# A change to a kernel

A Trainium2 kernel in raw Bass. Each change is traced through the code before it is run; then its result is given, and at the end why.

## The inputs

From the reference program:

~~~python
D_MODEL = 1024
BATCH = 1
SEQ = 256
DEPTH = 2
N_A = DEPTH // 2
N_B = DEPTH - N_A
N_DENSE = (DEPTH + 1) // 2
N_MOE = DEPTH // 2
HEAD_DIM = 128
N_HEADS_A = D_MODEL // HEAD_DIM
N_KV_HEADS_A = 2
GROUP_A = N_HEADS_A // N_KV_HEADS_A
N_IDX_HEADS = 8
IDX_DIM = 64
MAX_TOPK = 256
N_HEADS_B = D_MODEL // HEAD_DIM
ROPE_THETA = 500000.0
ROT_FRAC = 4
Q_BLOCK = 128
NORM_EPS = 1e-6
D_FF = 2816
N_EXPERTS = 8
TOP_K_EXPERTS = 2
A_Q = N_HEADS_A * HEAD_DIM
A_K = N_KV_HEADS_A * HEAD_DIM
A_V = N_KV_HEADS_A * HEAD_DIM
A_QI = N_IDX_HEADS * IDX_DIM
A_KI = IDX_DIM
A_WI = N_IDX_HEADS
A_IN = A_Q + A_K + A_V + A_QI + A_KI + A_WI
A_SPLITS = (A_Q, A_Q + A_K, A_Q + A_K + A_V, A_Q + A_K + A_V + A_QI, A_Q + A_K + A_V + A_QI + A_KI)
KV_B = 2 * N_HEADS_B * HEAD_DIM
kernel_name = "yoco_dsa_stickbreaking_moe_block"
_drawn_inputs = setup_inputs
def setup_inputs(seed: int = 0) -> dict:
    key = jax.random.key(seed)
    ks = iter(jax.random.split(key, 32))
    def w(shape, fan_in):
        return jax.random.normal(next(ks), shape, jnp.float32) * (fan_in ** -0.5)
    def gain(shape):
        return 1.0 + 0.02 * jax.random.normal(next(ks), shape, jnp.float32)
    return {
        "x": jax.random.normal(next(ks), (BATCH, SEQ, D_MODEL), jnp.float32),
        "a_norm_w": gain((N_A, D_MODEL)),
        "a_w_in": w((N_A, D_MODEL, A_IN), D_MODEL),
        "a_q_norm_w": gain((N_A, HEAD_DIM)),
        "a_k_norm_w": gain((N_A, HEAD_DIM)),
        "a_w_out": w((N_A, A_Q, D_MODEL), A_Q),
        "kv_norm_w": gain((D_MODEL,)),
        "kv_w": w((D_MODEL, KV_B), D_MODEL),
        "b_norm_w": gain((N_B, D_MODEL)),
        "b_w_q": w((N_B, D_MODEL, N_HEADS_B * HEAD_DIM), D_MODEL),
        "b_w_out": w((N_B, N_HEADS_B * HEAD_DIM, D_MODEL), N_HEADS_B * HEAD_DIM),
        "ffn_norm_w": gain((DEPTH, D_MODEL)),
        "dense_w_gate_up": w((N_DENSE, D_MODEL, 2 * D_FF), D_MODEL),
        "dense_w_down": w((N_DENSE, D_FF, D_MODEL), D_FF),
        "moe_router_w": w((N_MOE, D_MODEL, N_EXPERTS), D_MODEL),
        "moe_w_gate_up": w((N_MOE, N_EXPERTS, D_MODEL, 2 * D_FF), D_MODEL),
        "moe_w_down": w((N_MOE, N_EXPERTS, D_FF, D_MODEL), D_FF),
    }
def setup_inputs(seed=0):
    import zlib
    import numpy as np
    out = dict(_drawn_inputs(seed))
    spreads = {}
    factors = {'a_q_norm_w': 3.475, 'a_k_norm_w': 3.697, 'kv_norm_w': 2.736, 'b_norm_w': 3.362}
    for name, (base, spread) in spreads.items():
        noise = np.random.default_rng([zlib.crc32(name.encode()), seed]).standard_normal(out[name].shape)
        drawn = base * np.exp(spread * noise) if base else spread * noise
        out[name] = __import__('jax').numpy.asarray(drawn.astype(out[name].dtype))
    for name, factor in factors.items():
        out[name] = (out[name] * factor).astype(out[name].dtype)
    return out
~~~

## The kernel

This version passes the check below. Parts that the changes do not touch are left out, as marked.

~~~python
import concourse.bass as bass
from concourse import mybir
from concourse.alu_op_type import AluOpType as ALU
from contextlib import ExitStack
P = 128
TOK = 256
NT = TOK // P
DM = 1024
KD = DM // P
HD = 128
NH = 8
NKV = 2
GROUP = NH // NKV
IH, ID = 8, 64
A_IN = 2120
C_K, C_V, C_QI, C_KI, C_WI = 1024, 1280, 1536, 2048, 2112
TOPK = 64
# ... lines 18 to 23 stand in the diff
JOBS = NEXP * CHUNKS
RING = 4
EPS = 1e-6
SCALE = HD ** -0.5
NOT_CAUSAL = -1.0e38
TAKEN = -2.0e38
MASKED = -1.0e30
STRICT_BOUND = 2.0 ** 100
NO_SLOT = -1.0e4
# ... lines 33 to 38 left out
T_IN, T_OUT, T_DENSE = 0, 5, 7
T_BQ, T_BK, T_BV, T_BO = T_DENSE + STEPS, T_DENSE + STEPS + 2, T_DENSE + STEPS + 4, T_DENSE + STEPS + 6
T_MOE = T_BO + 2
E_COLS = (1536, 1280)
# ... lines 43 to 46 left out
X_PARTS = STEPS
I_COLS, I_HALF = 584, 292
IN_TILES = {2: ((0, 256), (C_K, 256)), 3: ((256, 512),), 4: ((768, 256), (C_V, 256))}
def program(nc, x, a_norm_w, a_w_in, a_q_norm_w, a_k_norm_w, a_w_out, kv_norm_w, kv_w, b_norm_w,
# ... lines 51 to 56 left out
    with ctx:
        def sb(name, shape, dt=f32):
            return ctx.enter_context(nc.sbuf_tensor(name, shape, dt))
        def sem(name):
            return ctx.enter_context(nc.semaphore(name))
        dn_ring = sb("dn_ring", [P, RING, 2048])
        with nc.sbuf_tensor("e_ring", [P, E_RING, 3072], f32) as e_ring:
            pass
        up_ring = sb("up_ring", [P, RING, 4096])
        up_hi = sb("up_hi", [P, 2, 2048], f32r)
        up_lo = sb("up_lo", [P, 2, 2048], f32r)
        with nc.sbuf_tensor("dn_more", [P, 2, 2048], f32) as dn_more:
            pass
        uT_in = dn_more[:, 0, :].rearrange("p (k t) -> p k t", k=KD)
        dn_hi = sb("dn_hi", [P, 2, DM], f32r)
        dn_lo = sb("dn_lo", [P, 2, DM], f32r)
        cst = sb("cst", [P, K_END])
        h = sb("h", [P, NT, DM])
# ... lines 75 to 82 stand in the diff
        work = sb("work", [P, 6 * 384])
        kT_a = sb("kT_a", [P, NKV, TOK])
        norm_rows = sb("norm_rows", [5 * KD, P])
        nw = sb("nw", [P, 5 * KD])
        qk_w = sb("qk_w", [P, 2, HD])
        router = sb("router", [P, KD, NEXP])
        mean_sq = sb("mean_sq", [P, 4, NT, 2])
        rs = sb("rs", [P, 4, NT])
        one_out = sb("one_out", [1, 1])
        qk_rs = sb("qk_rs", [P, NT, NH + NKV])
        q_table = sb("q_table", [P, 4, NT, 16])
        w_idx = sb("w_idx", [P, NT, IH])
        top8 = sb("top8", [P, NT, 8])
        soft = sb("soft", [P, 3, NT * NH])
        rt = sb("rt", [P, 10, NT, NEXP])
        slot_of = sb("slot_of", [P, NT, JOBS + 1])
        gate_of = sb("gate_of", [P, NT, JOBS + 1])
        n_last_job = sb("n_last_job", [P, 1], i32)
        rows_f = sb("rows_f", [P, 8, NT, NEXP])
        rows_i = sb("rows_i", [P, 2, NT], i32)
        tick = sb("tick", [1, 1])[:, :]
        rows_x = sb("rows_x", [P, 2, NT], i32)
        x_rows = nc.dram_tensor("x_rows", (JOBS * SLOTS, DM), f32, kind="Internal").ap()
        y_rows = nc.dram_tensor("y_rows", (JOBS * SLOTS, DM), f32, kind="Internal").ap()
        ident, before, upto = cst[:, K_ID:K_ID + P], cst[:, K_BEFORE:K_BEFORE + P], cst[:, K_UPTO:K_UPTO + P]
# ... lines 108 to 113 left out
        pj_rest = work[:, 0:NT * (A_IN - DM)].rearrange("p (t c) -> p t c", t=NT)
# ... lines 115 to 142 left out
        att = take(3072).rearrange("p (h c) -> p h c", h=NH)
        u_flat = u[:, :, :].rearrange("p t c -> p (t c)")
        def two_heads(v):
            return v.rearrange("p (h c) -> p h c", h=2)
        sp = [two_heads(v) for v in (work[:, 0:768], work[:, 768:1536], work[:, 1536:2304], take(768))]
        minus_ones = take(P)
        not_strict = hid_hi[:, 0:P]
        ident_r = hid_hi[:, P:2 * P]
        d_silu = work[:, 0:1024].rearrange("p (b f c) -> p b f c", b=2, f=2)
# ... lines 152 to 157 stand in the diff
            return (v[:, :].rearrange("p (f c) -> p f c", f=2) for v in (hid_hi, hid_lo))
        m_hid = e_mem[:, 0:1152]
        m_pick = work[:, 1536:1536 + NT * SLOTS].rearrange("p (t c) -> p t c", t=NT)
        m_pickT = work[0:SLOTS, 1792:1792 + TOK]
        q_flat = q_T[:, :, :].rearrange("p h t -> p (h t)")
        h_T = q_T
        route_T = work[:, 0:TOK]
        router_wide = qk_w[:, :, :].rearrange("p a (k e) -> p (a k) e", e=32)
        sum_places = cst[:, K_SUM:K_SUM + NEXP]
        m_y = q_flat[0:SLOTS, 0:DM]
        m_u = q_flat[:, DM:DM + KD * SLOTS]
        m_u_now = work[:, 768:768 + KD * SLOTS]
        m_hT = e_mem[:, 1152:1152 + GROUPS * 1152].rearrange("p (g c) -> p g c", g=GROUPS)
        y_first = u
        m_x = u[:, 0, 0:768]
        m_xT = u[:, 1, 0:768]
        y_second = e_ring[:, E_SLOTS[0], 0:NT * DM].rearrange("p (t c) -> p t c", t=NT)
        with nc.psum_tensor("e_ps", [P, 8, 512], f32) as e_ps:
# ... lines 176 to 181 stand in the diff
        bank = [pair[i // 2][:, 512 * (i % 2):512 * (i % 2) + 512] for i in range(8)]
        ident_in, consts_in, rows_in, qkw_in, router_in = (sem(n) for n in
            ("ident_in", "consts_in", "rows_in", "qkw_in", "router_in"))
        x_in = [sem(f"x_in{t}") for t in range(NT)]
        idx_first = sem("idx_first")
        warm_set, tables_set = sem("warm_set"), sem("tables_set")
        uT_act, uT_dve, in_h, in_l, proj_ps = (sem(n) for n in ("uT_act", "uT_dve", "in_h", "in_l", "proj_ps"))
        up_in = [sem(f"up_in{s}") for s in range(RING)]
        dn_in = [sem(f"dn_in{s}") for s in range(RING)]
        up_h, up_l, up_used = sem("up_h"), sem("up_l"), sem("up_used")
        dn_h, dn_l, dn_used = sem("dn_h"), sem("dn_l"), sem("dn_used")
        router_l = sem("router_l")
        nw_ps, nw_done = sem("nw_ps"), sem("nw_done")
        h_done = sem("h_done")
# ... lines 196 to 201 stand in the diff
        idx_qk, rel_done = sem("idx_qk"), sem("rel_done")
        qk_ms, qk_root, qk_rstd, qk_roped, bias_done = (sem(n) for n in ("qk_ms", "qk_root", "qk_rstd", "qk_roped", "bias_done"))
        qk_T, qk_T_sb = sem("qk_T"), sem("qk_T_sb")
        logits_ps, rowmax_done, exp_done, prob_done = sem("logits_ps"), sem("rowmax_done"), sem("exp_done"), sem("prob_done")
        probT_ps, probT_act, probT_dve = sem("probT_ps"), sem("probT_act"), sem("probT_dve")
        o_ps, o_h, o_l = sem("o_ps"), sem("o_h"), sem("o_l")
        res_ps = sem("res_ps")
        dve_chain = sem("dve_chain")
        silu_done, hid_raw, hid_h, hid_l = sem("silu_done"), sem("hid_raw"), sem("hid_h"), sem("hid_l")
# ... lines 211 to 234 left out
        def up_tile(n, cols=512):
            return up_ring[:, n % RING, 0:KD * cols].rearrange("p (k c) -> p k c", k=KD)
# ... lines 237 to 245 left out
        def ffn_up(s):
            return up_ring[:, s, :].rearrange("p (k g c) -> p k g c", k=KD, g=2)
# ... lines 248 to 251 left out
        def dn_ring_slot(m):
            return (STEPS + expert_dn_slot(m) - 2) % RING
# ... lines 254 to 264 left out
        def up_arrived(n):
            return 16 * sum(2 if T_DENSE <= m < T_DENSE + STEPS or m in (T_IN + 2, T_IN + 4) else 1 for m in range(n % RING, n + 1, RING))
# ... lines 267 to 270 left out
        def job_dn_arrived(m, k):
            before = dn_arrived(max(n for n in range(STEPS) if n % RING == dn_ring_slot(m))) if expert_dn_slot(m) >= 2 else 0
            uses = [expert_dn_slot(j) for j in range(STEPS)]
# ... lines 274 to 276 left out
        def job_free(m, k):
            last_user = m - E_DN_RING if m >= E_DN_RING else max(range(m, STEPS, E_DN_RING)) - STEPS
            return k * (2 * STEPS) + 2 * (STEPS + last_user + 1)
# ... lines 280 to 288 left out
        def job_piece(first, i, p, k):
            return k * (2 * STEPS) + (2 * (first + i) + p)
        def buffer(ring, n, cols):
            return ring[:, n % 2, 0:cols]
# ... lines 293 to 301 left out
        def _(sp):
            for t in range(NT):
                sp.dma_start(h[:, t, :], x[0, P * t:P * t + P, :]).then_inc(x_in[t], 16)
            def columns(n, w, *blocks):
                if n >= RING:
                    sp.wait_ge(*((up_used, 2 * (n - RING + 1)) if n - RING < T_OUT else (up_l, split_end(n - RING))))
                src = w.rearrange("(k p) c -> p k c", p=P)
                cols, at = sum(size for _, size in blocks), 0
                for c0, size in blocks:
                    sp.dma_start(up_tile(n, cols)[:, :, at:at + size], src[:, :, c0:c0 + size]).then_inc(up_in[n % RING], 16)
# ... lines 312 to 327 left out
            for i in range(STEPS + DN_LATE):
                if i < STEPS:
                    n = T_DENSE + i
                    sp.wait_ge(*((up_used, 2 * (n - RING + 1)) if n - RING < T_OUT else (up_l, split_end(n - RING))))
                    for g in range(2):
                        sp.dma_start(ffn_up(n % RING)[:, :, g, :], dup[:, :, g, FSTEP * i:FSTEP * (i + 1)])\
# ... lines 334 to 341 left out
            for first, w, c0 in ((T_BQ, b_w_q[0], 0), (T_BK, kv_w, 0), (T_BV, kv_w, DM), (T_BO, b_w_out[0], 0)):
                for j in range(2):
                    columns(first + j, w, (c0 + 512 * j, 512))
            eup = moe_w_gate_up[0].rearrange("e (k p) (g c) -> e p k g c", p=P, g=2)
            edn = moe_w_down[0].rearrange("e (m p b) n -> e p m (b n)", p=P, b=2)
            def expert_up(i, e):
                g, k, c0 = i // 8, 2 * (i % 4), sum(E_COLS[:i // 8])
                src = eup[bass.ds(e, 1), :, k:k + 2, i % 8 // 4, c0:c0 + E_COLS[g]]
# ... lines 350 to 353 left out
            sp.wait_ge(dn_used, 2 * STEPS)
            expert_dn(0, 0)
            expert_dn(1, 0)
            for i in range(RING):
                sp.wait_ge(up_l, split_end(T_MOE + i - RING))
# ... lines 359 to 361 left out
            sp.wait_ge(dn_l, 2 * STEPS)
            for m in range(2, E_DN_RING):
                expert_dn(m, 0)
            sp.wait_ge(up_used, 2 * T_MOE)
            for i in range(RING + 1, E_RING):
                expert_up(i, 0)
            def job(k, e, next_e, first=False, last=False):
                for step in range(E_UP):
                    i = step + E_RING
                    if i < E_UP or not last:
                        sp.wait_ge(up_used, tile_done(step, k))
                        expert_up(i % E_UP, e if i < E_UP else next_e)
                    for m in range(STEPS):
# ... lines 375 to 396 left out
        def _(pe):
# ... lines 398 to 411 left out
            def product(ps, a_hi, a_lo, b_hi, b_lo, start, stop, shared=False):
                pe.matmul(ps, a_hi, b_hi, start=start, stop=False, skip_group_check=shared)
                pe.matmul(ps, a_hi, b_lo, start=False, stop=False, skip_group_check=shared)
                return pe.matmul(ps, a_lo, b_hi, start=False, stop=stop, skip_group_check=shared)
            def token_columns(n, t, ps, cols=512, o_before=None):
                hi, lo = (buffer(b, n, 4 * cols).rearrange("p (k c) -> p k c", k=4) for b in (up_hi, up_lo))
                for j in range(4):
# ... lines 419 to 421 left out
                    mm = product(ps[:, 0:cols], uT_hi[:, k, P * t:P * t + P], uT_lo[:, k, P * t:P * t + P],
                                 hi[:, j, :], lo[:, j, :], k == 0, k == KD - 1)
                return mm
            pe.wait_ge(warm_set, 1)
            for _ in range(5):
                pe.matmul(bank[2][:, 0:256], work[:, 0:P], work[:, 0:256], start=True, stop=True)
            pe.wait_ge(ident_in, 16)
            for t in range(NT):
                pe.wait_ge(x_in[t], 16)
                for k in range(KD):
# ... lines 432 to 436 left out
            pe.transpose(bank[0][:, 0:5 * KD], norm_rows[:, :], ident[0:5 * KD, 0:5 * KD]).then_inc(nw_ps, 1)
            def index_products(half, t, js):
                for g in range(2):
                    for j in js:
# ... lines 441 to 443 left out
                        mm = pe.matmul(bank[2 * t + g][:, 0:I_HALF], uT_in[:, k, P * t:P * t + P],
                                       index_tile(half)[:, j, I_HALF * g:I_HALF * g + I_HALF], start=(k == 0), stop=(k == KD - 1))
                return mm
            def project_split(j, half, t):
                if t == 0:
                    pe.wait_ge(up_l, 2 * j + half + 1)
# ... lines 450 to 454 left out
                if t == 1:
                    mm.then_inc(up_used, 1)
                elif half == 1:
                    mm.then_inc(proj_ps, 1)
            def project(j, t, ks=range(KD)):
# ... lines 460 to 464 left out
                for k in ks:
                    mm = pe.matmul(bank[(NT * j + t) % 4][:, 0:cols], uT_in[:, k, P * t:P * t + P], up_tile(j, cols)[:, k, :],
                                   start=(k == 0), stop=(k == KD - 1))
                if ks[-1] == KD - 1:
                    mm.then_inc(up_used, 1)
# ... lines 470 to 478 left out
            def index_scores(t, heads, first_bank):
                keys = P * (t + 1)
                for n, i in enumerate(heads):
# ... lines 482 to 492 left out
            def logits(g):
                i0, n, t, ps, _ = softmax_part(g)
                keys, per_bank = P * (t + 1), min(n, 512 // (P * (t + 1)))
                for m in range(n):
                    i = i0 + m
                    pe.matmul(ps[:, keys * m:keys * m + keys], q_T[:, i, P * t:P * t + P], kT_a[:, i // GROUP, 0:keys],
                              start=(m % per_bank == 0), stop=False, skip_group_check=True)
                for b in range(n // per_bank):
                    part = ps[:, keys * per_bank * b:keys * per_bank * (b + 1)].rearrange("p (i s) -> p i s", i=per_bank)
                    mm = pe.matmul(part, ident_r, bias[t].unsqueeze(1).to_broadcast([P, per_bank, keys]),
                                   start=False, stop=True, skip_group_check=True)
# ... lines 504 to 512 left out
            def weighted_values(heads, p):
                for i in heads:
                    ps, v = pair[p][:, TOK * (i % 4):TOK * (i % 4) + TOK], slice(HD * (i // GROUP), HD * (i // GROUP) + HD)
                    pe.matmul(ps, v_raw[:, 0, v], probT[:, i, 0:TOK], start=True, stop=False)
                    mm = pe.matmul(ps[:, P:TOK], v_raw[:, 1, v], probT[:, i, TOK:TOK + P], start=False, stop=True)
# ... lines 518 to 522 left out
            for t in range(NT):
                index_products(0, t, (2, 3)).then_inc(up_used, 1)
            pe.wait_ge(up_in[1], up_arrived(1))
            for t in range(NT):
                index_products(1, t, range(4)).then_inc(up_used, 1)
# ... lines 528 to 572 left out
            for n in range(2 * T_OUT, 2 * T_OUT + 4):
                (_, part), half = tile_part(n), n % 2
                pe.wait_ge(up_l, n + 1)
# ... lines 576 to 589 left out
                mm.then_inc(up_used, 1)
            def columns_tokens(n, p0, c0s, second_half=None, uT_before=None):
                hi, lo = (buffer(b, n, 2048).rearrange("p (k c) -> p k c", k=4) for b in (up_hi, up_lo))
                for b, c0 in enumerate(c0s):
                    if b == 2 and second_half is not None:
                        second_half()
                    for j in range(4):
                        if b == 0 and j % 2 == 0 and uT_before is not None:
                            pe.wait_ge(uT_l, uT_before + j // 2 + 1)
                        k = 4 * (n % 2) + j
# ... lines 600 to 605 stand in the diff
                    if i >= 2 and n % 2 == 0:
                        pe.wait_ge(hid_raw, i - 1)
                    if i == 1 and n % 2 == 0:
                        widened(1)
                    columns_tokens(n, i % 2, (0, FSTEP, P, FSTEP + P),
                                   (lambda: uT_half(1, 1)) if i == 0 and n % 2 == 0 else None,
                                   2 * (n % 2) if i == 0 else None)
            def dense_dn(i):
                d_hi, d_lo = d_parts(i)
                for f in range(2):
                    n = 2 * i + f
                    pe.wait_ge(dn_l, n + 1)
                    if f == 0:
                        pe.wait_ge(hid_l, i + 1)
                    last = n == 2 * STEPS - 1
                    for t, half in ((0, 0), (1, 0), (0, 1), (1, 1)):
                            c = slice(512 * half, 512 * half + 512)
                            mm = product(bank[4 + 2 * t + half], d_hi[:, f, P * t:P * t + P], d_lo[:, f, P * t:P * t + P],
                                         buffer(dn_hi, n, DM)[:, c], buffer(dn_lo, n, DM)[:, c], n == 0, last)
                            if last and (t, half) != (1, 1):
# ... lines 626 to 632 stand in the diff
            uT_half(2, 0)
            uT_half(2, 1)
            for j in range(4):
                for half in range(2):
                    n = 2 * (T_BQ + j) + half
                    pe.wait_ge(up_l, n + 1)
                    if j == 1 and half == 0:
                        widened(2)
                    columns_tokens(n, (bq_pair + bk_pair)[j], (0, HD, 2 * HD, 3 * HD),
                                   (lambda: pe.wait_ge(wide_done, 2)) if j == 1 and half == 0 else None,
                                   4 + 2 * j + 2 * half if j % 2 == 0 else None)
            def sticks_z(j):
                if j == 3:
                    pe.wait_ge(stick_done, 1)
                for i in (2 * j, 2 * j + 1):
                    ps = bank[2 * (j % 3) + i % 2]
                    pe.matmul(ps[:, 0:TOK], kT_b[:, i, 0:P], q_T[:, i, :], start=True, stop=False, skip_group_check=True)
                    pe.matmul(ps[:, TOK:TOK + P], kT_b[:, i, P:TOK], q_T[:, i, P:TOK], start=False, stop=False, skip_group_check=True)
                    diagonal = ps[:, 0:2 * TOK].rearrange("p (b c) -> p b c", b=2)[:, :, 0:P]
                    mm = pe.matmul(diagonal, ident_r, not_strict.unsqueeze(1).to_broadcast([P, 2, P]),
                                   start=False, stop=False, skip_group_check=True)
                mm.then_inc(z_ps, 1)
            def sticks_kept(j):
                pe.wait_ge(sp_done, j + 1)
                for i in range(2):
                    ps, src = bank[2 * (j % 3) + i], sp[j][:, i, :]
                    pe.matmul(ps[:, 0:TOK], upto, src[:, 0:TOK], start=False, stop=False, skip_group_check=True)
                    pe.matmul(ps[:, P:TOK], minus_ones, src[:, TOK:TOK + P], start=False, stop=False, skip_group_check=True)
                    mm = pe.matmul(ps[:, TOK:TOK + P], upto, src[:, TOK:TOK + P], start=False, stop=True, skip_group_check=True)
                mm.then_inc(kept_ps, 1)
            def weighted_heads(half, p):
                for i in range(4 * half, 4 * half + 4):
                    if i % 2 == 0:
                        pe.wait_ge(stick_done, i // 2 + 1)
                    ps = pair[p][:, TOK * (i % 4):TOK * (i % 4) + TOK]
                    pe.matmul(ps, v_b[:, 0, HD * i:HD * i + HD], att[:, i, 0:TOK], start=True, stop=False)
                    mm = pe.matmul(ps[:, P:TOK], v_b[:, 1, HD * i:HD * i + HD], att[:, i, TOK:TOK + P], start=False, stop=True)
                mm.then_inc(o_ps, 1)
            def values(m):
                n = 2 * T_BV + m
                pe.wait_ge(up_l, n + 1)
# ... lines 674 to 679 left out
                mm.then_inc(up_used, 1)
# ... lines 681 to 705 left out
            def router_round(half):
                pe.wait_ge(hT_act, half + 1)
                pe.wait_ge(hT_dve, half + 1)
                for t in range(NT):
                    for place in range(4):
                        mm = pe.matmul(bank[2 * t][32 * place:32 * place + 32, 0:P], router_wide[:, 4 * half + place, :],
                                       h_T[:, 4 * half + place, P * t:P * t + P], start=(half == 0), stop=(half == 1),
                                       tile_position=(0, 32 * place), skip_group_check=True)
# ... lines 714 to 721 left out
            for n in range(2 * T_BO, 2 * T_BO + 4):
                (_, part), half = tile_part(n), n % 2
                pe.wait_ge(up_l, n + 1)
# ... lines 725 to 735 left out
                mm.then_inc(up_used, 1)
# ... lines 737 to 752 left out
            def on_third(out, a, w, place, start, stop):
                return pe.matmul(out, a, w, start=start, stop=stop, tile_position=(0, THIRD * place), skip_group_check=True)
            def gather_first():
                pe.wait_ge(e_pick, 1)
                for k in range(KD):
# ... lines 758 to 764 left out
                    if k % 2 == 1:
                        mm.then_inc(first_gather if k < KD - 1 else e_gather, 1)
            def part_of(v, place):
                return v[THIRD * place:THIRD * place + THIRD, :]
            def expert_up(k, i):
# ... lines 770 to 774 left out
                elif tile == 0:
# ... lines 776 to 782 left out
                for j in range(2):
                    k_row = 2 * (tile % 4) + j
                    for n in range(3):
                        rows = m_u_now[:, SLOTS * k_row + THIRD * n:SLOTS * k_row + THIRD * n + THIRD]
                        for place in range(4):
                            out = ps[THIRD * place:THIRD * place + THIRD, n, 0:cols].rearrange("p (m c) -> p m c", c=64)
                            mm = on_third(out, rows, w[:, j, :, 64 * place:64 * place + 64], place,
                                          k_row == 0, k_row == KD - 1)
                mm.then_inc(up_used, 1)
# ... lines 792 to 795 left out
            def expert_dn(k, i):
# ... lines 797 to 804 left out
                def left(f):
                    start, stop = i == 0 and f == 0, i == STEPS - 1 and f == 1
# ... lines 807 to 812 left out
                def right(f):
                    start, stop = i == 0 and f == 0, i == STEPS - 1 and f == 1
# ... lines 815 to 817 left out
                if i < STEPS - 1:
# ... lines 819 to 867 left out
        def _(act):
            act.dma_start(cst[:, 0:P], consts[:, 0:P]).then_inc(ident_in, 16)
            for r, w in ((NORM_A, a_norm_w), (NORM_F0, ffn_norm_w), (NORM_KV, kv_norm_w.unsqueeze(0)), (NORM_B, b_norm_w)):
                n = KD * w.shape[0]
                act.dma_start(norm_rows[KD * r:KD * r + n, :], w.rearrange("l (k c) -> (l k) c", c=P)).then_inc(rows_in, 16)
            def copy(out_, in_, scale=1.0):
                return act.activation(out_, in_, ACT.Copy, scale=scale)
            def up_piece(n, unsplit=0):
                tile, part = tile_part(n)
                if part == 0:
                    act.wait_ge(up_in[tile % RING], up_arrived(tile))
                if n >= 2 * T_IN + 6:
                    act.wait_ge(up_used, n - 3 if n in (2 * T_OUT, 2 * T_OUT + 1) else n - 1)
                copy(buffer(up_hi, n, 2048), raw_piece(n)).then_inc(up_h, 1 + unsplit)
            def dn_piece(n):
# ... lines 883 to 886 left out
                copy(buffer(dn_hi, n, DM), ffn_dn((n // 2) % RING)[:, n % 2, :]).then_inc(dn_h, 1)
# ... lines 888 to 905 left out
            def uT_half(n, half, norm):
                for b in (2 * half, 2 * half + 1):
                    act.wait_ge(uT_ps, 4 * n + b + 1)
                    for k in (2 * b, 2 * b + 1):
                        c = 256 * (k % 2)
                        e = copy(uT_hi[:, k, :], bank[uT_bank[n][b]][:, c:c + TOK], nw[:, KD * norm + k:KD * norm + k + 1])
                    e.then_inc(uT_h, 1)
            def output_part(n, ps):
                act.wait_ge(o_ps, n + 1)
                for part in range(2):
                    c = 4 * (n % 2) + 2 * part
                    copy(uT_hi[:, c:c + 2, :], pair[ps][:, 512 * part:512 * part + 512].rearrange("p (i t) -> p i t", i=2))\
                        .then_inc(o_h, 1)
            act.wait_ge(warm_set, 1)
            act.activation(one_out[:, :], work[0:1, 0:1], ACT.Sqrt).then_inc(up_h, 4)
            act.wait_ge(nw_done, 1)
            for b in (0, 2):
                act.wait_ge(uT_ps, b + 1)
                for k in (2 * b, 2 * b + 1):
                    c = 256 * (k % 2)
                    e = copy(uT_in[:, k, :], bank[uT_bank[0][b]][:, c:c + TOK], nw[:, KD * NORM_A + k:KD * NORM_A + k + 1])
# ... lines 927 to 930 left out
            def proj_copy(j, t):
                act.wait_ge(*((proj_ps, j - 1) if j < 4 and t == 0 else (up_used, 2 * j + t + 1)))
                cols = sum(size for _, size in IN_TILES[j])
                copy(in_rows[j][:, t, :], bank[(NT * j + t) % 4][:, 0:cols], rs[:, 0, t:t + 1]).then_inc(proj_sb, 1)
# ... lines 935 to 958 left out
            def heads_T(n, ps):
                act.wait_ge(qk_T, n + 1)
                dst = kT_a[:, :, :] if n == 0 else q_T[:, 2 * (n - 1):2 * n, :]
                copy(dst, ps.rearrange("p (i t) -> p i t", i=2)).then_inc(qk_T_sb, 1)
# ... lines 963 to 972 left out
            def weights_T(g):
                i0, n, _, ps, _ = softmax_part(g)
                act.wait_ge(probT_ps, g + 1)
                copy(probT[:, i0:i0 + n, P:], ps.rearrange("p (i s) -> p i s", i=n)).then_inc(probT_act, 1)
            act.wait_ge(uT_act, 2)
            act.wait_ge(uT_dve, 2)
            for half in range(2):
                c = slice(4 * half, 4 * half + 4)
                copy(uT_hi[:, c, :], uT_in[:, c, :]).then_inc(in_h, 1)
            up_piece(4)
            up_piece(5)
            for t in range(NT):
                act.wait_ge(up_used, 3 + t)
                act.wait_ge(rs_done, t + 1)
                for g in range(2):
                    copy(index_rows[:, t, I_HALF * g:I_HALF * g + I_HALF], bank[2 * t + g][:, 0:I_HALF], rs[:, 0, t:t + 1])\
                        .then_inc(proj_sb, 1)
            act.wait_ge(idx_T, 1)
            for n in range(2):
                copy(qiT[:, 2 * n:2 * n + 2, :], bank[4 + n].rearrange("p (j t) -> p j t", j=2)).then_inc(idx_T_sb, 1)
            copy(kiT, bank[6][:, 0:TOK]).then_inc(idx_T_sb, 1)
# ... lines 994 to 1032 left out
            output_part(1, 3)
            up_piece(2 * T_OUT + 3)
            act.activation(one_out[:, :], ones[0:1, 0:1], ACT.Sqrt)
            squares_half(1, 0)
            up_piece(14)
            uT_half(1, 0, NORM_F0)
            up_piece(15)
            squares_half(1, 1)
            uT_half(1, 1, NORM_F0)
# ... lines 1042 to 1047 stand in the diff
                act.activation(d_silu[:, i % 2], d_silu[:, i % 2], ACT.Silu).then_inc(silu_done, 1)
                dn_piece(2 * i)
                act.wait_ge(hid_raw, i + 1)
                if 1 <= i < STEPS - 1:
                    act.wait_ge(dn_used, 2 * i)
                d_hi, d_lo = d_parts(i)
                copy(d_hi, d_raw[:, i % 2]).then_inc(hid_h, 1)
                dn_piece(2 * i + 1)
            n = 2 * T_BQ
# ... lines 1057 to 1062 left out
            act.wait_ge(up_used, 2 * T_BQ + 3)
# ... lines 1064 to 1066 left out
            act.wait_ge(up_used, 2 * T_BQ + 4)
# ... lines 1068 to 1084 left out
            def values_copy(half):
                for t in range(NT):
                    if t == 0:
                        act.wait_ge(v_ps, half + 1)
                    else:
                        act.wait_ge(up_used, 2 * (T_BV + half + 1))
                    copy(v_b[:, t, 512 * half:512 * half + 512], bank[6 + t], rs[:, 2, t:t + 1]).then_inc(v_sb, 1)
# ... lines 1092 to 1111 left out
            def stream_T(half):
                act.wait_ge(hT_ps, 2 * half + 1)
                copy(h_T[:, 4 * half:4 * half + 4, 0:P], bank[4 + 2 * half].rearrange("p (j c) -> p j c", j=4)).then_inc(hT_act, 1)
# ... lines 1115 to 1120 left out
            copy(route_T[:, 0:P], bank[0][:, 0:P]).then_inc(routeT_act, 1)
            roots(3)
            for b, known in ((0, first_u_act), (2, e_u_now)):
                act.wait_ge(first_gather, b + 1)
                for k in (2 * b, 2 * b + 1):
                    c = slice(SLOTS * k, SLOTS * k + SLOTS)
                    e = copy(m_u_now[:, c], bank[gather_bank[b]][:, SLOTS * (k % 2):SLOTS * (k % 2) + SLOTS],
                             nw[:, KD * NORM_F1 + k:KD * NORM_F1 + k + 1])
# ... lines 1129 to 1133 left out
            def gathered(k):
                act.wait_ge(e_u, k + 1)
                act.wait_ge(up_used, tile_done(-1, k))
                copy(m_u_now, m_u).then_inc(e_u_now, 1)
            def silu_step(k, g, first=False):
                act.wait_ge(up_used, tile_done(8 * g + 3, k))
# ... lines 1140 to 1143 left out
            def result(k):
                act.wait_ge(dn_used, job_piece(STEPS, STEPS - 1, 1, k))
                act.wait_ge(y_out, 16 * k + 16)
                copy(m_y[:, 0:512], bank[3][0:SLOTS, :]).then_inc(e_y_left, 1)
                copy(m_y[0:32, 768:1024], bank[3][96:128, 0:256])
                copy(m_y[32:64, 768:1024], bank[3][96:128, 256:512]).then_inc(e_y_act, 1)
# ... lines 1150 to 1161 left out
            def iteration(k, i, last=False):
                if i == FIRST and not last:
                    fetch(k + 1)
                if i == 8 and last:
                    act.wait_ge(e_pickT, 1)
                    copy(m_pickT, bank[4][0:SLOTS, 256:256 + TOK]).then_inc(e_pickT_sb, 1)
# ... lines 1168 to 1189 left out
        def _(pool):
# ... lines 1191 to 1194 left out
            for j, (angle, first) in enumerate(((cos, 0), (sin, 16), (cos, 16), (sin, 0))):
# ... lines 1196 to 1204 left out
            for part in range(X_PARTS):
                pool.wait_ge(up_used, 2 * (T_DENSE + part))
                clear(x_rows, 1 + (JOBS - 1) * part // X_PARTS, 1 + (JOBS - 1) * (part + 1) // X_PARTS, x_cleared)
            pool.wait_ge(dn_used, 2 * STEPS)
# ... lines 1209 to 1216 left out
            def folded(v):
                for n in (4, 2, 1):
                    then_next(pool.tensor_tensor(v[:, :, 0:n], v[:, :, 0:n], v[:, :, n:2 * n], ALU.add))
# ... lines 1220 to 1222 left out
            rank, routed, gate, misc = rt[:, 3], rt[:, 5], rt[:, 7], rt[:, 9]
            row, second, first_row, second_row, gate1, gate2, kept, spare = (rows_f[:, j] for j in range(8))
            then_next(pool.tensor_tensor(row, rank, expert_row, ALU.add))
            for c in range(1, CHUNKS):
                then_next(pool.tensor_scalar(spare, rank, SLOTS * c - NO_SLOT, float((NEXP - 1) * SLOTS), ALU.is_ge, ALU.mult))
                then_next(pool.tensor_tensor(row, row, spare, ALU.add))
# ... lines 1229 to 1233 left out
            then_next(pool.tensor_tensor(gate1, gate, spare, ALU.mult))
            then_next(pool.tensor_tensor(gate2, gate, second, ALU.mult))
            first_row, second_row = (folded(v) for v in (first_row, second_row))
            then_next(pool.tensor_scalar(rows_x[:, 0, :].unsqueeze(2), first_row, NO_SLOT, None, ALU.add))
            then_next(pool.tensor_scalar(rows_x[:, 1, :].unsqueeze(2), second_row, NO_SLOT, None, ALU.add))
# ... lines 1239 to 1245 left out
            then_next(pool.tensor_scalar(spare[:, 0, 0:1], misc[:, 0, 6:7], float(SLOTS), float((NEXP - 1) * SLOTS) - NO_SLOT,
                                         ALU.mult, ALU.add))
# ... lines 1248 to 1251 left out
            then_next(pool.tensor_tensor(second_row, second_row, first_row, ALU.add))
            then_next(pool.tensor_scalar(rows_i[:, 0, :].unsqueeze(2), first_row, NO_SLOT, None, ALU.add))
            then_next(pool.tensor_scalar(rows_i[:, 1, :].unsqueeze(2), second_row, NO_SLOT, None, ALU.add))
# ... lines 1255 to 1261 left out
            pool.wait_ge(up_used, tile_done(8, last_job))
# ... lines 1263 to 1268 left out
        def _(dve):
# ... lines 1270 to 1276 left out
            def mean(n, t):
                dve.wait_ge(sumsq, 4 * n + NT + t + 1)
                dve.scalar_tensor_tensor(rs[:, n, t:t + 1], mean_sq[:, n, t, 0:1], EPS, mean_sq[:, n, t, 1:2], ALU.add, ALU.add)\
# ... lines 1280 to 1291 left out
            def widen(n):
                dve.wait_ge(wide_ps, n)
                if n == 2:
                    dve.tensor_scalar(rs_wide[:, 0, :], bank[7][:, 0:TOK], SCALE, None, ALU.mult)
                dve.tensor_copy(rs_wide[:, n - 1, :], bank[(6, 7)[n - 1]][:, 0:TOK]).then_inc(wide_done, 1)
            def up_piece(n, unsplit=0):
                dve.wait_ge(up_h, n + 1)
                dve.tensor_tensor(buffer(up_lo, n, 2048), raw_piece(n), buffer(up_hi, n, 2048).bitcast(f32),
                                  ALU.subtract).then_inc(up_l, 1 + unsplit)
            def dn_piece(n):
                dve.wait_ge(dn_h, n + 1)
                dve.tensor_tensor(buffer(dn_lo, n, DM), ffn_dn((n // 2) % RING)[:, n % 2, :],
                                  buffer(dn_hi, n, DM).bitcast(f32), ALU.subtract).then_inc(dn_l, 1)
            def uT_half(m, n, half, norm):
                for b in (2 * half, 2 * half + 1):
                    dve.wait_ge(uT_h, 4 * (m - 1) + b + 1)
                    for k in (2 * b, 2 * b + 1):
                        c = 256 * (k % 2)
                        last = dve.scalar_tensor_tensor(uT_lo[:, k, :], bank[uT_bank[n][b]][:, c:c + TOK],
                                                        nw[:, KD * norm + k:KD * norm + k + 1],
                                                        uT_hi[:, k, :].bitcast(f32), ALU.mult, ALU.subtract)
                    last.then_inc(uT_l, 1)
            def output_part(n, ps):
                for part in range(2):
                    dve.wait_ge(o_h, 2 * n + part + 1)
                    c = slice(4 * (n % 2) + 2 * part, 4 * (n % 2) + 2 * part + 2)
                    dve.tensor_tensor(uT_lo[:, c, :], pair[ps][:, 512 * part:512 * part + 512].rearrange("p (i t) -> p i t", i=2),
                                      uT_hi[:, c, :].bitcast(f32), ALU.subtract).then_inc(o_l, 1)
            def add_half(tile0, first_bank, res0, half):
                for t in range(NT):
                    if t == 0:
                        dve.wait_ge(res_ps, res0 + half + 1)
                    else:
                        dve.wait_ge(up_used, 2 * tile0 + 3 + half)
                    c = slice(512 * half, 512 * half + 512)
                    dve.tensor_tensor(h[:, t, c], h[:, t, c], bank[first_bank + 2 * half + t], ALU.add).then_inc(h_done, 1)
            def rope(v, half, tables):
# ... lines 1329 to 1339 left out
                return dve.tensor_tensor(x2, t3, t4, ALU.add)
# ... lines 1341 to 1345 left out
            dve.memset(work[:, 0:256], 0.0).then_inc(warm_set, 1)
            dve.memset(top8[:, 0, :], 0.0).then_inc(up_l, 4)
            dve.wait_ge(nw_ps, 1)
            dve.tensor_copy(nw[:, :], bank[0][:, 0:5 * KD]).then_inc(nw_done, 1)
            dve.wait_ge(nw_done, 1)
            for b in (1, 3):
                dve.wait_ge(uT_ps, b + 1)
                for k in (2 * b, 2 * b + 1):
                    c = 256 * (k % 2)
                    last = dve.tensor_scalar(uT_in[:, k, :], bank[uT_bank[0][b]][:, c:c + TOK],
                                             nw[:, KD * NORM_A + k:KD * NORM_A + k + 1], None, ALU.mult)
# ... lines 1357 to 1359 left out
            for half in range(2):
                c = slice(4 * half, 4 * half + 4)
                dve.wait_ge(in_h, half + 1)
                dve.tensor_tensor(uT_lo[:, c, :], uT_in[:, c, :], uT_hi[:, c, :].bitcast(f32), ALU.subtract).then_inc(in_l, 1)
# ... lines 1364 to 1376 left out
            def add_score(t, i):
                if i:
                    reads(done[t])
                done[t] = mark(dve.scalar_tensor_tensor(score[t], rel[t][:, i, :], w_idx[:, t, i:i + 1],
                                                        masks[t] if i == 0 else score[t], ALU.mult, ALU.add))
# ... lines 1382 to 1432 left out
            dve.tensor_tensor(router_wide[:, :, 0:NEXP], router[:, :, :],
                              nw[:, KD * NORM_F1:KD * NORM_F1 + KD].unsqueeze(2).to_broadcast([P, KD, NEXP]),
# ... lines 1435 to 1477 left out
            up_piece(14)
            uT_half(1, 1, 0, NORM_F0)
            add_half(T_OUT, 2, 0, 1)
            up_piece(15)
            uT_half(1, 1, 1, NORM_F0)
            diagonal(1)
            for i in range(STEPS):
                up_piece(2 * (T_DENSE + i + 1))
# ... lines 1486 to 1502 stand in the diff
                dve.wait_ge(hid_h, i + 1)
                d_hi, d_lo = d_parts(i)
                dve.tensor_tensor(d_lo, d_raw[:, i % 2], d_hi.bitcast(f32), ALU.subtract).then_inc(hid_l, 1)
                dn_piece(2 * i + 1)
            for half in range(2):
                for t in range(NT):
                    c = slice(512 * half, 512 * half + 512)
                    if (t, half) != (1, 1):
                        dve.wait_ge(down_done, NT * half + t + 1)
                    else:
                        dve.wait_ge(dn_used, 2 * STEPS)
                    dve.scalar_tensor_tensor(h[:, t, c], bank[4 + 2 * t + half], rs[:, 1, t:t + 1], h[:, t, c],
                                             ALU.mult, ALU.add).then_inc(h_done, 1)
# ... lines 1516 to 1521 left out
            def scaled_heads(dst, ps, factor=1):
                return dve.tensor_tensor(dst, ps[:, :].rearrange("p (i t) -> p i t", i=4),
                                         rs_wide[:, factor:factor + 1, :].to_broadcast([P, 4, TOK]), ALU.mult)
# ... lines 1525 to 1533 left out
            dve.wait_ge(up_used, 2 * (T_BQ + 2))
# ... lines 1535 to 1537 left out
            dve.wait_ge(up_used, 2 * (T_BK + 1))
# ... lines 1539 to 1541 left out
            dve.wait_ge(up_used, 2 * (T_BK + 2))
# ... lines 1543 to 1546 left out
            def softplus(j):
                dve.wait_ge(z_log, j + 1)
                dve.scalar_tensor_tensor(sp[j], both_banks(pair[j % 3]), 0.0, sp[j], ALU.max, ALU.add).then_inc(sp_done, 1)
# ... lines 1550 to 1562 left out
            def stream_T(half):
                dve.wait_ge(hT_ps, 2 * half + 2)
                dve.tensor_copy(h_T[:, 4 * half:4 * half + 4, P:TOK], bank[5 + 2 * half].rearrange("p (j c) -> p j c", j=4))\
# ... lines 1566 to 1571 left out
            lg, gt, eq, rank, fits, routed, ex, gate = (rt[:, j] for j in range(8))
            misc = rt[:, 9]
            first_rank, first_scale = misc[:, :, 7:8], ex[:, :, 0:1]
            wide = [P, NT, NEXP]
            dve.wait_ge(routeT_ps, 2)
            dve.tensor_copy(route_T[:, P:TOK], bank[2][:, 0:P]).then_inc(routeT_dve, 1)
# ... lines 1578 to 1586 left out
            dve.tensor_tensor(gt, lg, second.to_broadcast(wide), ALU.is_gt)
            reads(mark(dve.tensor_tensor(eq, lg, second.to_broadcast(wide), ALU.is_equal)))
            for t in range(NT):
                dve.tensor_tensor_scan(rank[:, t, :], ones[:, 0:NEXP], eq[:, t, :], 0.0, ALU.mult, ALU.add)
            reads(mark(dve.tensor_scalar(misc[:, :, 1:2], misc[:, :, 0:1], -1.0, 2.0, ALU.mult, ALU.add)))
            reads(mark(dve.tensor_tensor(fits, rank, misc[:, :, 1:2].to_broadcast(wide), ALU.is_le)))
            reads(mark(dve.tensor_tensor(fits, fits, eq, ALU.mult)))
            dve.tensor_tensor(routed, fits, gt, ALU.add).then_inc(sel_done, 1)
# ... lines 1595 to 1606 left out
            reads(mark(dve.tensor_scalar(rank, ranks, -NO_SLOT, None, ALU.add)))
# ... lines 1608 to 1612 left out
            slots = [dve.tensor_scalar(slot_of[:, :, NEXP * c:NEXP * (c + 1)], rank, NO_SLOT - SLOTS * c, None, ALU.add)
                     for c in range(CHUNKS)]
            reads(mark(slots[-1]))
            def first_slots(b):
                dve.wait_ge(*((first_gather, b + 1) if b < 3 else (e_gather, 1)))
                for k in (2 * b, 2 * b + 1):
                    c = slice(SLOTS * k, SLOTS * k + SLOTS)
                    e = dve.tensor_scalar(m_u_now[:, c], bank[gather_bank[b]][:, SLOTS * (k % 2):SLOTS * (k % 2) + SLOTS],
                                          nw[:, KD * NORM_F1 + k:KD * NORM_F1 + k + 1], None, ALU.mult)
# ... lines 1622 to 1629 left out
            def gathered(k):
# ... lines 1631 to 1635 left out
                w = nw[:, KD * NORM_F1:KD * (NORM_F1 + 1)].unsqueeze(1).unsqueeze(3).to_broadcast([P, 3, KD, THIRD])
                dve.tensor_tensor(m_u.rearrange("p (k n t) -> p n k t", n=3, t=THIRD),
                                  m_xT.rearrange("p (n k t) -> p n k t", n=3, t=THIRD), w, ALU.mult).then_inc(e_u, 1)
            def add_saved(rows_in, rows, which, t):
                dve.wait_ge(rows_in[t], 16)
                reads(mark(dve.scalar_tensor_tensor(h[:, t, :], rows[:, t, :], rows_f[:, which, t, 0:1], h[:, t, :], ALU.mult, ALU.add)))
            def add_scattered(k, half):
                for t in range(NT):
                    c = slice(512 * half, 512 * half + 512)
                    dve.wait_ge(e_scatter, NT * half + t + 1)
                    dve.scalar_tensor_tensor(h[:, t, c], (pair[3], pair[0])[t][:, c], gate_of[:, t, bass.ds(k + 1, 1)], h[:, t, c],
                                             ALU.mult, ALU.add).then_inc(e_added, 1)
            def hidden_step(k, g):
                cols = hidden_cols(g)
                dve.wait_ge(e_silu, group_done(g, k))
                dve.wait_ge(up_used, tile_done(8 * g + 7, k))
# ... lines 1652 to 1656 left out
            def result(k):
                dve.wait_ge(dn_used, job_piece(STEPS, STEPS, 0, k))
# ... lines 1659 to 1678 left out
            def late_routing():
# ... lines 1680 to 1686 left out
                for t in range(NT):
                    last = dve.tensor_tensor_scan(rows_f[:, 1, t, :], ones[:, 0:NEXP], routed[:, t, :], 0.0, ALU.mult, ALU.add)
                last.then_inc(x_free, 1)
                dve.tensor_scalar(n_last_job[:, :], misc[:, 0, 6:7], float(NEXP - 1), None, ALU.add).then_inc(e_u, 1)
                dve.wait_ge(route_exp, 1)
                reads(mark(dve.tensor_tensor(ex, ex, routed, ALU.mult)))
                reads(mark(dve.tensor_reduce(misc[:, :, 3:4], ex, AX.X, ALU.add)))
                reads(mark(dve.reciprocal(misc[:, :, 4:5], misc[:, :, 3:4])))
                reads(mark(dve.tensor_tensor(gate, ex, misc[:, :, 4:5].to_broadcast(wide), ALU.mult)))
                for c in range(CHUNKS):
                    last = dve.tensor_copy(gate_of[:, :, 1 + NEXP * c:1 + NEXP * (c + 1)], gate)
# ... lines 1698 to 1709 left out
def shape_constants():
# ... lines 1711 to 1725 left out
    angle = np.arange(TOK, dtype=np.float32)[:, None] * inv.astype(np.float32)[None, :]
# ... lines 1727 to 1732 left out
def kernel(**inputs):
# ... lines 1734 to 1741 left out
    args.append(nc.dram_tensor("out_0", (1, TOK, DM), mybir.dt.float32, kind="ExternalOutput").ap())
    program(nc, *args)
    return run_bass_kernel_spmd(nc, [arrays], core_ids=[0]).results[0]["out_0"]
~~~

## The check

Each version is built for the chip and then run in the instruction-level simulator with its race detector on. The run must end, and the outputs must be finite and agree with the reference within bounds. A version can fail by a data race, a semaphore race, a deadlock, NaN or inf, wrong values, a read of memory that it has not written, or a refusal by the build. The simulator fills memory that was never written with NaN and refuses most reads of bytes that still belong to an earlier tile.

## Change 1, to the kernel above

~~~diff
--- before.py
+++ after.py
@@ -18,6 +18,7 @@
 F = 2816
 FSTEP = 256
 STEPS = F // FSTEP
+WIDE_FROM = 2
 NEXP = 8
 SLOTS = 96
 CHUNKS = -(-TOK // SLOTS)
@@ -75,8 +76,8 @@
         u = sb("u", [P, NT, DM])
         with nc.sbuf_tensor("e_mem", [P, 4096], f32) as e_mem:
             pass
-        uT_hi = sb("uT_hi", [P, KD, TOK], f32r)
-        uT_lo = sb("uT_lo", [P, KD, TOK], f32r)
+        uT_parts = sb("uT_parts", [P, 2, KD, TOK], f32r)
+        uT_hi, uT_lo = uT_parts[:, 0], uT_parts[:, 1]
         q_T = sb("q_T", [P, NH, TOK])
         hid_hi = sb("hid_hi", [P, 512], f32r)
         hid_lo = sb("hid_lo", [P, 512], f32r)
@@ -152,6 +153,7 @@
         rs_wide = kT_a
         rs_diag = work[:, 2048:2304]
         d_raw = work[:, 1024:2048].rearrange("p (b f c) -> p b f c", b=2, f=2)
+        d_both = work[:, 0:2048].rearrange("p (g b f c) -> p g b f c", g=2, b=2, f=2)
         def d_parts(i):
             if i == STEPS - 1:
                 return uT_hi[:, 0:2, :], uT_lo[:, 0:2, :]
@@ -176,6 +178,7 @@
             pass
         pair = [ctx.enter_context(nc.psum_tensor(f"pair{i}", [P, 1024], f32)) for i in range(4)]
         gate_ps, up_ps = e_ps[:, 0:3, :], e_ps[:, 5:8, :]
+        d_banks = e_ps[:, 0:4, :]
         uT_bank = ((4, 5, 6, 7), (0, 1, 6, 7), (2, 3, 4, 5))
         bq_pair, bk_pair = (0, 3), (1, 2)
         gather_bank = (4, 5, 7, 3)
@@ -196,6 +199,8 @@
         sumsq, ms_done, root_done, rs_done = (sem(n) for n in ("sumsq", "ms_done", "root_done", "rs_done"))
         diag_done, wide_ps, wide_done = sem("diag_done"), sem("wide_ps"), sem("wide_done")
         down_done, gate_scaled = sem("down_done"), sem("gate_scaled")
+        gate_added, up_added = sem("gate_added"), sem("up_added")
+        low_copied = sem("low_copied")
         uT_ps, uT_h, uT_l = sem("uT_ps"), sem("uT_h"), sem("uT_l")
         proj_sb = sem("proj_sb")
         idx_roped, idx_T, idx_T_sb = sem("idx_roped"), sem("idx_T"), sem("idx_T_sb")
@@ -600,6 +605,23 @@
                         mm = product(pair[p0][:, TOK * b:TOK * b + TOK], hi[:, j, c0:c0 + P], lo[:, j, c0:c0 + P],
                                      uT_hi[:, k, :], uT_lo[:, k, :], k == 0 and b % 2 == 0, k == KD - 1, shared=True)
                 mm.then_inc(up_used, 1)
+            def dense_up_wide(i):
+                for n in (2 * (T_DENSE + i), 2 * (T_DENSE + i) + 1):
+                    pe.wait_ge(up_l, n + 1)
+                    hi, lo = (buffer(b, n, 2048).rearrange("p (k c) -> p k c", k=4) for b in (up_hi, up_lo))
+                    for b, c0 in enumerate((0, FSTEP, P, FSTEP + P)):
+                        if n % 2 == 0 and b < 2:
+                            if i > WIDE_FROM:
+                                pe.wait_ge((gate_added, up_added)[b], i - WIDE_FROM)
+                            elif b == 0:
+                                pe.wait_ge(hid_raw, i)
+                        for j in range(4):
+                            k = 4 * (n % 2) + j
+                            pe.matmul(d_banks[:, b, :].rearrange("p (s t) -> p s t", s=2), hi[:, j, c0:c0 + P], uT_parts[:, :, k, :],
+                                      start=(k == 0), stop=False, skip_group_check=True)
+                            mm = pe.matmul(d_banks[:, b, 0:TOK], lo[:, j, c0:c0 + P], uT_hi[:, k, :],
+                                           start=False, stop=(k == KD - 1), skip_group_check=True)
+                    mm.then_inc(up_used, 1)
             def dense_up(i):
                 for n in (2 * (T_DENSE + i), 2 * (T_DENSE + i) + 1):
                     pe.wait_ge(up_l, n + 1)
@@ -626,7 +648,10 @@
                                 mm.then_inc(down_done, 1)
                     mm.then_inc(dn_used, 1)
             for i in range(STEPS):
-                dense_up(i)
+                if i < WIDE_FROM:
+                    dense_up(i)
+                else:
+                    dense_up_wide(i)
                 if i > 0:
                     dense_dn(i - 1)
             dense_dn(STEPS - 1)
@@ -1042,6 +1067,12 @@
             roots(1)
             for i in range(STEPS):
                 up_piece(2 * (T_DENSE + i + 1))
+                if i >= WIDE_FROM:
+                    act.wait_ge(up_used, 2 * (T_DENSE + i + 1))
+                    act.wait_ge(hid_raw, i - 1)
+                    act.wait_ge(hid_l, i - 1)
+                    copy(d_both[:, :, i % 2], d_banks.rearrange("p (f g) (s t) -> p g f s t", g=2, s=2)[:, :, :, 1, :])\
+                        .then_inc(low_copied, 1)
                 if i < STEPS - 1:
                     up_piece(2 * (T_DENSE + i + 1) + 1)
                 act.wait_ge(gate_scaled, i + 1)
@@ -1486,17 +1517,29 @@
                 if i == 0:
                     widen(1)
                     dve.wait_ge(wide_done, 1)
-                if i < STEPS - 1:
+                if i < STEPS - 1 and i < WIDE_FROM:
                     up_piece(2 * (T_DENSE + i + 1) + 1)
                 gate, up = (pair[i % 2][:, :].rearrange("p (f c) -> p f c", f=2)[:, :, TOK * g:TOK * g + TOK] for g in range(2))
                 dve.wait_ge(up_used, 2 * (T_DENSE + i + 1))
                 if i >= 2:
                     dve.wait_ge(hid_raw, i - 1)
+                if i >= WIDE_FROM:
+                    wide = d_banks.rearrange("p (f g) (s t) -> p f g s t", g=2, s=2)
+                    dve.wait_ge(low_copied, i - WIDE_FROM + 1)
+                    dve.tensor_tensor(d_silu[:, i % 2], wide[:, :, 0, 0, :], d_silu[:, i % 2], ALU.add).then_inc(gate_added, 1)
+                    dve.wait_ge(gate_added, i - WIDE_FROM + 1)
+                    gate = d_silu[:, i % 2]
                 dve.tensor_tensor(d_silu[:, i % 2], gate, rs_wide[:, 0:1, :].to_broadcast([P, 2, TOK]), ALU.mult)\
                    .then_inc(gate_scaled, 1)
-                dve.wait_ge(silu_done, i + 1)
                 if i >= 2:
                     dve.wait_ge(hid_h, i - 1)
+                if i >= WIDE_FROM:
+                    dve.tensor_tensor(d_raw[:, i % 2], wide[:, :, 1, 0, :], d_raw[:, i % 2], ALU.add).then_inc(up_added, 1)
+                    up = d_raw[:, i % 2]
+                    if i < STEPS - 1:
+                        up_piece(2 * (T_DENSE + i + 1) + 1)
+                    dve.wait_ge(up_added, i - WIDE_FROM + 1)
+                dve.wait_ge(silu_done, i + 1)
                 dve.tensor_tensor(d_raw[:, i % 2], d_silu[:, i % 2], up, ALU.mult).then_inc(hid_raw, 1)
                 dn_piece(2 * i)
                 dve.wait_ge(hid_raw, i + 1)
~~~

### Trace

1. Hunks in order.
- `WIDE_FROM = 2`; `STEPS` = 2816/256 = 11, so wide steps are i = 2..10.
- `uT_hi`, `uT_lo` become halves of one tensor `uT_parts` [P, 2, 8, 256] f32r, same bytes.
- `d_both` views `work[:, 0:2048]` as g, b, f, c.
- `d_banks` = `e_ps[:, 0:4, :]`, PSUM banks 0..3 under the name `e_ps`.
- New semaphores `gate_added`, `up_added`, `low_copied`.
- PE: `dense_up_wide` writes `d_banks`, reads `up_hi`, `up_lo`, `uT_parts`, waits on `up_l`, `gate_added`, `up_added`, `hid_raw`.
- PE loop picks narrow or wide.
- ACT: a copy from `d_banks` into `d_both[:, :, i % 2]`.
- DVE: two adds, the second `up_piece` moved, `silu_done` wait moved below `hid_h`.

2. Layout. `work` offset = g·1024 + b·512 + f·256 + c, so g=0 is `d_silu[:, b]` and g=1 is `d_raw[:, b]`. Bank b holds columns c0 = 0, FSTEP, P, FSTEP+P. `ffn_up` is "k g c" with c = 256, so banks are gate f0, up f0, gate f1, up f1, i.e. bank = 2f + g, as "(f g)" says. Slot s=0 gets hi·uT_hi + lo·uT_hi, slot s=1 gets hi·uT_lo. ACT copies s=1 into [g, f]; DVE adds s=0 at `wide[:, :, g, 0, :]`. The sum is the three terms of `product`. `uT_parts` takes the span of the two old tensors, so `e_mem` still overlays it.

3. Legality and accumulation. The wide matmul writes 2 × 256 fp32 = one bank, with moving operand [P, 2, 256] at step 2048 elements, inside the tensor's row. The Trainium skill, page PSUM, states that a first matmul clears the written-bits of its whole bank; `start=(k == 0)` covers all 512 columns, and the second matmul and k = 1..7 accumulate. One group per bank. Each DVE add has one PSUM input; the ACT copy has three free dims and fp32 output. `e_ps` is written by PE before any read under that name, all four banks in full.

4. Counts and cycles. `up_used` rises once per n, as before, reaching 2·(7+i+1): 20 at i=2, 36 at i=10. `low_copied`, `gate_added`, `up_added` reach i−1 after step i; waits `i - WIDE_FROM + 1` match, and PE's `i - WIDE_FROM` names step i−1. Cycle question at step i: PE order is up(i), dn(i−1), up(i+1). up(i+1) needs `up_l` for piece 2(8+i), done at the top of DVE trip i, then `gate_added`, `up_added` of trip i. These need `low_copied`, which needs `up_used` of step i, done before up(i+1), and `hid_raw` i−1, `hid_l` i−1 from earlier trips. ACT's first `up_piece` n = 2(8+i) waits `up_used` ≥ n−1, first half of step i; the second waits n = full step i, comes after the copy, and DVE's matching piece waits only on it. DVE's `hid_h` ≥ i−1 is from trip i−2. No cycle; at i=10 both engines skip the second piece.

5. PE overwriting banks. At i=2, `hid_raw` ≥ 2 follows the DVE product of step 1, which read `pair[1]` up columns after `silu_done`, itself after the gate read; steps 0 and 1 are finished with banks 0..3. For i ≥ 3: bank 0 waits `gate_added` i−2, the add of step i−1 that read banks 0 and 2, which waited `low_copied`, so ACT's read of all four banks is done. Bank 1 waits `up_added`, the read of banks 1 and 3. Banks 2 and 3 follow both waits. Closed for i=3 (values 1, 1) through i=10 (8, 8).

6. ACT and DVE on one bank. The Trainium skill, page PSUM, warns that two engines reading one bank collide. DVE's first bank read follows `dve.wait_ge(low_copied, ...)`. ACT's next copy follows `up_used` of step i+1, which follows both adds of step i. They never overlap.

7. ACT's copy into `work`. Slot i%2 was last used at step i−2. `d_silu`: Silu, then the DVE product reading it; `hid_raw` ≥ i−1 covers both. `d_raw`: written by the product, read by the low-part subtract (`hid_l` ≥ i−1) and by ACT's own `copy(d_hi, ...)`, whose `hid_h` the subtract waited for. All these earlier users are behind the two waits. `rs_diag` at 2048..2304 lies outside.

8. DVE chains. Gate add, then `wait_ge(gate_added)`, then the in-place scale. Up add reads ACT's data, covered by `low_copied`; `wait_ge(up_added)` precedes the product that reads it; `silu_done` still precedes that product. The Trainium skill, page VectorE: DVE Perf Modes, says a same-engine read-after-write needs a semaphore, and both new ones have it. Silu on ACT waits `gate_scaled`. The moved `up_piece` overwrites `up_lo` buffer 1 after `up_h`, which follows `up_used` of the full step i.

9. The last step writes `uT_hi[:, 0:2]`, `uT_lo[:, 0:2]` through `d_parts(10)`. ACT waits `hid_raw` ≥ 11, downstream of `up_used` 36, so PE's reads of `uT_parts` are complete. For i=2 the reads of `uT_lo` were ordered by the `uT_l` waits of step 0.

10. After the loop, who next writes banks 0..3? `uT_half(2, ·)` uses `uT_bank[2]` = 2, 3, 4, 5 and `columns_tokens` uses `pair[0]`. PE first runs `dense_dn(10)`, waiting `hid_l` ≥ 11, which follows the product and both adds of step 10, and ACT's copy. Those writes under `pair` start fresh groups or transposes before reads; the PE body of `uT_half` is left out. Banks 4..7 of `dense_dn` are disjoint from `d_banks`.

11. Semaphore race question: each new semaphore has one incrementing engine, in order, by 1. Can `low_copied` run two ahead of DVE's wait? Copy i+1 needs `up_used` of step i+1, which needs the adds of step i, so it cannot. The total count grows by three; the full list is not printed, so the total cannot be formed. SBUF use is unchanged.

12. Weighing. No printed line leaves a fault: indices, counts and orders all agree. The riskiest new access is PE's restart of banks 0..3 at each wide step, now single-buffered and aliased with `pair`, closed by `pe.wait_ge((gate_added, up_added)[b], i - WIDE_FROM)` and, at i=2, `pe.wait_ge(hid_raw, i)`. The arithmetic keeps the same three terms in fp32. The forecast is a pass.

Verdict before the run: it passes the check (chance of passing: 77 in 100).

### Result

The version passed the check. It also gave the right result on a Trainium2 chip.

## Why change 1 passed

A near version read memory that it had not written, or went out of bounds:

~~~text
RuntimeError: Attempt to read data for psum tensor e_ps (id: 1) accessed memory that's potentially conflicting with
  - pair0 (line 179, 
~~~

From that version to this one:

~~~diff
--- before.py
+++ after.py
@@ -618,7 +618,7 @@
                         for j in range(4):
                             k = 4 * (n % 2) + j
-                            pe.matmul(bank[b][:, :].rearrange("p (s t) -> p s t", s=2), hi[:, j, c0:c0 + P], uT_parts[:, :, k, :],
+                            pe.matmul(d_banks[:, b, :].rearrange("p (s t) -> p s t", s=2), hi[:, j, c0:c0 + P], uT_parts[:, :, k, :],
                                       start=(k == 0), stop=False, skip_group_check=True)
-                            mm = pe.matmul(bank[b][:, 0:TOK], lo[:, j, c0:c0 + P], uT_hi[:, k, :],
+                            mm = pe.matmul(d_banks[:, b, 0:TOK], lo[:, j, c0:c0 + P], uT_hi[:, k, :],
                                            start=False, stop=(k == KD - 1), skip_group_check=True)
                     mm.then_inc(up_used, 1)
~~~

The weakest place is the double naming of PSUM banks 0..3. `d_banks = e_ps[:, 0:4, :]` covers the same bytes as `pair[0]` and `pair[1]`, of which `bank[0..3]` are slices. The new readers, ACT's `copy(d_both[:, :, i % 2], d_banks.rearrange(...))` and the two DVE adds from `wide`, all read under the name `e_ps`.

The deciding rule is the simulator's, given in the check and repeated by the message: most reads of bytes that still belong to another tile are refused. The lines that meet it are the two matmuls of `dense_up_wide`, which write `d_banks[:, b, :]` and `d_banks[:, b, 0:TOK]`. The first covers 2 × 256 = 512 columns with `start=(k == 0)`, so banks 0..3 are fully written as `e_ps` before `up_used` reaches 20 at i = 2.

The near version wrote `bank[b]` instead. Banks 0 and 1 then belonged to `pair0`, and the message names `e_ps` conflicting with `pair0`. The refused instruction is not printed; likely it is ACT's copy at i = 2, the first read of `d_banks`. Both names give the same addresses, so the near version would likely compute the same on a chip (not run).

Ordering rests on `pe.wait_ge((gate_added, up_added)[b], i - WIDE_FROM)`, `pe.wait_ge(hid_raw, i)` and `dve.wait_ge(low_copied, ...)`.

The trace in hindsight. The forecast was right. Step 3 decided it: "`e_ps` is written by PE before any read under that name, all four banks in full" is the check that the near version failed. Steps 5 and 6 closed the bank ordering; the counts hold (`up_used` 20 and 36, waits 1 to 8). Step 12 ranked the bank restart as riskiest and mentioned the aliasing only in passing. Step 4 relied on the left-out `tile_part` and `dn_piece` waits, step 10 on PE's left-out `uT_half`, and step 2 assumed that `e_mem` still overlays `uT_parts`. The run settles those, the return to the `pair` names after the loop, and the semaphore total left open in step 11.

To carry over. When a change adds a second tensor view over PSUM banks that already have another name, check that the writer and every reader of those bytes use the same tensor name, and that the write covers all columns read.
